# A change to a kernel

A Trainium2 kernel in Tile for eight cores. Each change is traced through the code before it is run; then its result is given, and at the end why.

## The inputs

From the reference program:

~~~python
D_MODEL = 1024
BATCH = 1
SEQ = 512
DEPTH = 2
MEM_LEN = 256
D_FF = 2816
D_CONV = 512
CONV_WIDTH = 31
D_SGU = 512
SGU_GROUPS = 4
SGU_CHUNK = 128
SGU_GROUP_DIM = D_SGU // SGU_GROUPS
NSA_HEADS = 8
NSA_KV_GROUPS = 2
NSA_HEADS_PER_GROUP = NSA_HEADS // NSA_KV_GROUPS
NSA_HEAD_DIM = 64
CMP_LEN = 32
CMP_STRIDE = 16
SEL_BLOCK = 64
TOP_N = 16
WINDOW = 512
Q_BLOCK = 128
X_HEADS = 4
X_HEAD_DIM = 128
N_BRANCHES = 3
NEG_INF = -1e30
FORCE_SCORE = 1e4
EPS = 1e-6
COLS_CONV = 2 * D_CONV
COLS_SGU = 2 * D_SGU
COLS_Q = NSA_HEADS * NSA_HEAD_DIM
COLS_KV = 3 * 2 * NSA_KV_GROUPS * NSA_HEAD_DIM
COLS_NSA_GATE = NSA_HEADS * 3
COLS_MERGE = N_BRANCHES * D_MODEL
IN_COLS = COLS_CONV + COLS_SGU + COLS_Q + COLS_KV + COLS_NSA_GATE + COLS_MERGE
SPLITS = [COLS_CONV,
          COLS_CONV + COLS_SGU,
          COLS_CONV + COLS_SGU + COLS_Q,
          COLS_CONV + COLS_SGU + COLS_Q + COLS_KV,
          COLS_CONV + COLS_SGU + COLS_Q + COLS_KV + COLS_NSA_GATE]
~~~

The reference program's inputs, by name, type and shape, before any split over the cores:

~~~text
x: bfloat16 [1, 512, 1024]
mem: bfloat16 [1, 256, 1024]
norm_ffn1: bfloat16 [2, 1024]
ffn1_wi: bfloat16 [2, 1024, 5632]
ffn1_wo: bfloat16 [2, 2816, 1024]
norm_mix: bfloat16 [2, 1024]
w_in: bfloat16 [2, 1024, 6424]
conv_w: bfloat16 [2, 31, 512]
conv_b: bfloat16 [2, 512]
conv_ln_g: bfloat16 [2, 512]
conv_ln_b: bfloat16 [2, 512]
conv_out: bfloat16 [2, 512, 1024]
sgu_norm: bfloat16 [2, 512]
sgu_ws: bfloat16 [2, 4, 128, 128]
sgu_b: bfloat16 [2, 4, 128]
sgu_out: bfloat16 [2, 512, 1024]
nsa_q_norm: bfloat16 [2, 64]
nsa_k_norm: bfloat16 [2, 3, 64]
cmp_pe: bfloat16 [2, 2, 32, 64]
cmp_w1: bfloat16 [2, 2, 2048, 64]
cmp_w2: bfloat16 [2, 2, 64, 64]
nsa_out: bfloat16 [2, 512, 1024]
w_out: bfloat16 [2, 1024, 1024]
norm_xattn: bfloat16 [2, 1024]
mem_norm: bfloat16 [2, 1024]
xq: bfloat16 [2, 1024, 512]
xkv: bfloat16 [2, 1024, 1024]
xq_norm: bfloat16 [2, 128]
xk_norm: bfloat16 [2, 128]
xo: bfloat16 [2, 512, 1024]
norm_ffn2: bfloat16 [2, 1024]
ffn2_wi: bfloat16 [2, 1024, 5632]
ffn2_wo: bfloat16 [2, 2816, 1024]
~~~

## The kernel

This version passes the check below. Parts that the changes do not touch are left out, as marked.

~~~python
import ml_dtypes
import numpy as np
import concourse.bass as bass
from concourse import mybir
from concourse.kernels.custom_comms.mesh import (
    tile_mesh_allgather_device,
    tile_mesh_alltoall_device,
)
A = mybir.ActivationFunctionType
OP = mybir.AluOpType
AX = mybir.AxisListType
BF = mybir.dt.bfloat16
HF = mybir.dt.float16
# ... lines 14 to 20 left out
L = 2
T = 512
TH = 256
TS = 32
EPS = 1e-6
NEG = -1e30
# ... lines 27 to 39 left out
def _tables():
    ident = np.eye(128, dtype=np.float32)
    s = np.arange(128)
    dmask = np.where(s[None, :] > s[:, None], NEG, 0.0).astype(np.float32)
# ... lines 44 to 50 left out
    tab = np.concatenate([ident, dmask, triu, cm, id2, valid], 1)
# ... lines 52 to 58 left out
def kernel(tc, ins, outs):
    nc = tc.nc
    V, S, PE, G = nc.vector, nc.scalar, nc.tensor, nc.gpsimd
    gate = [None]
    def dma(out, in_):
        i_ = nc.sync.dma_start(out=out, in_=in_)
        if gate[0] is not None:
            tc.add_manual_dep(i_.ins, gate[0].ins.name,
# ... lines 67 to 70 left out
    tab_d = nc.inline_tensor(tab_np.astype(ml_dtypes.bfloat16), name="tabs")
    rows_d = nc.inline_tensor(rows_np.astype(np.float16), name="alibi_rows")
    pid = nc.sync.partition_id()
    pools = {}
    import contextlib
    with contextlib.ExitStack() as st:
        def sb(name, bufs=1):
            return st.enter_context(tc.sbuf_pool(name=name, bufs=bufs))
# ... lines 79 to 100 stand in the diff
            t_ = rq.tile([128, n], F32, name="rqt", tag=f"rqt{n}")[:P]
            V.tensor_scalar(xe, x, scale, eps, op0=OP.mult, op1=OP.add)
            V.tensor_scalar(out.bitcast(I32), xe.bitcast(I32), -0.5, RS_M, op0=OP.mult, op1=OP.add)
            V.scalar_tensor_tensor(t_, out, RS_S, out, op0=OP.mult, op1=OP.mult)
            V.tensor_tensor(t_, t_, xe, op=OP.mult)
            V.scalar_tensor_tensor(t_, t_, RS_A, t_, op0=OP.add, op1=OP.mult)
            V.scalar_tensor_tensor(out, t_, RS_B, out, op0=OP.add, op1=OP.mult)
        def ST(h):
            return h
        def bc(ap_, axis, shape):
            return ap_.unsqueeze(axis).to_broadcast(shape)
        tab = cp.tile([128, 4 * 128 + 64 + 4], BF, name="tab")
        dma(out=tab[:], in_=tab_d[:, :])
        ident, dmask, triu = tab[:, 0:128], tab[:, 128:256], tab[:, 256:384]
        cmask, id2, validb = tab[:, 384:512], tab[:, 512:576], tab[:, 576:580]
        id16 = cp.tile([128, 128], HF, name="id16")
        V.tensor_copy(id16[:], ident)
        id32 = cp.tile([128, 128], F32, name="id32")
        V.tensor_copy(id32[:], ident)
        ones_d = cp.tile([128, 128], BF, name="ones_d")
        V.memset(ones_d[:], 1.0 / 16)
        ones_x = cp.tile([128, 128], BF, name="ones_x")
        V.memset(ones_x[:], 1.0)
        ones_c = cp.tile([128, 128], BF, name="ones_c")
        V.memset(ones_c[:], 1.0 / 512)
        hT = [stp.tile([128, 8, TS], F32, name=f"hT{h}") for h in range(2)]
        xin = [xp.tile([TS, 1024], BF, name=f"xin{h}", tag=f"nall{h}") for h in range(2)]
        for h in range(2):
            dma(out=xin[h][:], in_=ins["x"][0, bass.ds(pid * TS + h * TH, TS), :])
        G1R = (("norm_ffn1", 8), ("norm_mix", 8), ("norm_xattn", 8), ("mem_norm", 8),
               ("norm_ffn2", 8), ("xq_norm", 1), ("xk_norm", 1))
        G2R = (("conv_ln_g", 8), ("conv_ln_b", 8), ("conv_b", 1), ("nsa_q_norm", 1), ("nsa_k_norm", 3))
        gT = [{} for _ in range(L)]
        for l in range(L):
            for key, rws, width in (("a", G1R, 128), ("b", G2R, 64)):
                nrow = sum(r for _, r in rws)
                raw = cp.tile([nrow, width], BF, name=f"graw{key}{l}")
                o = 0
                for nm, r in rws:
                    src = ins[nm][l]
                    if nm == "nsa_k_norm":
# ... lines 142 to 145 left out
                pt = small16(f"gps{key}{l}", BF)
                PE.transpose(pt[:width, :nrow], raw[:, :], ident[:nrow, :nrow])
                gt = cp.tile([width, nrow], F32, name=f"gT{key}{l}")
                V.tensor_copy(gt[:], pt[:width, :nrow])
                o = 0
                for nm, r in rws:
                    gT[l][nm] = gt[:, o:o + r]
                    o += r
            kg8 = cp.tile([64, 3], F32, name=f"kg8{l}")
            V.tensor_scalar(kg8[:], gT[l]["nsa_k_norm"], 8.0, None, op0=OP.mult)
            gT[l]["kg8"] = kg8
            xqk = cp.tile([128, 2], F32, name=f"xqk{l}")
            V.tensor_scalar(xqk[:, 0:1], gT[l]["xq_norm"], 1.0, None, op0=OP.mult)
            V.tensor_scalar(xqk[:, 1:2], gT[l]["xk_norm"], float(128 ** 0.5), None, op0=OP.mult)
            gT[l]["xqk"] = xqk
        def load_ffn(l, which):
            wi = wp.tile([128, 8, 704], BF, name=f"wi{which}_{l}", tag="wi", bufs=2)
            wo = wp.tile([128, 3, 1024], BF, name=f"wo{which}_{l}", tag="wo", bufs=2)
# ... lines 164 to 173 left out
        def load_mid(l):
            w = {}
            win = ins["w_in"]
            wch = wp.tile([128, 8, 704], BF, name=f"wch{l}", tag="wch")
            wtk = wp.tile([128, 8, 387], BF, name=f"wtk{l}", tag="wtk")
# ... lines 179 to 197 left out
            cw2 = wp.tile([64, 2, 64], BF, name=f"cw2_{l}", tag="cw2")
            dma(out=cw2[:], in_=ins["cmp_w2"][l].rearrange("i j d -> j i d"))
            pe = wp.tile([64, 64], BF, name=f"pe{l}", tag="pe")
            dma(out=pe[:], in_=ins["cmp_pe"][l].rearrange("i l d -> (i l) d"))
            cwr = wp.tile([16, 128], BF, name=f"cwr{l}", tag="cwr")
# ... lines 203 to 205 left out
            wsr = wp.tile([128, 128], BF, name=f"wsr{l}", tag="wsr")
            dma(out=wsr[:], in_=ins["sgu_ws"][l, bass.ds(pid // 2, 1)].rearrange("a t s -> (a t) s"))
            sbr = wp.tile([1, 128], BF, name=f"sbr{l}", tag="sbr")
            dma(out=sbr[:], in_=ins["sgu_b"][l, bass.ds(pid // 2, 1), :])
            sgn = wp.tile([128, 64], BF, name=f"sgn{l}", tag="sgn")
# ... lines 211 to 213 left out
        def load_cw1(l, w):
            cw1 = wp.tile([128, 32, 64], BF, name=f"cw1_{l}", tag="cw1")
            for i in range(2):
                dma(out=cw1[i * 64:(i + 1) * 64], in_=ins["cmp_w1"][l, i].rearrange("(l d) j -> d l j", d=64))
            w["cw1"] = cw1
        def load_mid_b(l, w):
            w3 = wp.tile([128, 3, 4, 1024], BF, name=f"w3_{l}", tag="w3")
            xo = wp.tile([128, 4, 1024], BF, name=f"xo{l}", tag="xo")
            for i, nm in enumerate(("conv_out", "sgu_out", "nsa_out", "xo")):
                t_ = w3[:, i] if i < 3 else xo[:]
                for kk in range(0, 4, 2):
                    dma(out=t_[:, kk:kk + 2, :], in_=ins[nm][l, kk * 128:(kk + 2) * 128, :].rearrange("(k p) n -> p k n", p=128))
                w[nm] = t_
            wout = wp.tile([128, 8, 1024], BF, name=f"wout{l}", tag="wout")
# ... lines 228 to 230 left out
            xq = wp.tile([128, 8, 512], BF, name=f"xq{l}", tag="xq")
# ... lines 232 to 234 left out
        def prep_mid(l, w):
            pt = small16(f"cwps{l}", BF)
            PE.transpose(pt[:, 0:16], w["cwr"][:, :], ident[:16, :16])
            cwT = wp.tile([128, 16], F32, name=f"cwT{l}", tag="cwT")
            V.tensor_copy(cwT[:], pt[:, 0:16])
            cdg = wp.tile([128, 16, 64], BF, name=f"cdg{l}", tag="cdg")
            for i in range(16):
                V.tensor_scalar(cdg[:, i, :], id2, cwT[:, i:i + 1], None, op0=OP.mult)
            w["cdg"] = cdg
            pt = small16(f"wsps{l}", BF)
            PE.transpose(pt[:, 0:128], w["wsr"][:, :], ident)
            wsT = wp.tile([128, 128], BF, name=f"wsT{l}", tag="wsT")
            V.tensor_tensor(wsT[:], pt[:, 0:128], triu, op=OP.mult)
            w["wsT"] = wsT
            pt = small16(f"peps{l}", BF)
            PE.transpose(pt[:64, 0:64], w["pe"][:, :], ident[:64, :64])
            peT = wp.tile([128, 32], BF, name=f"peT{l}", tag="peT")
            for i in range(2):
                V.tensor_copy(peT[i * 64:(i + 1) * 64], pt[:64, i * 32:(i + 1) * 32])
            pb = [small(f"pebps{l}{i}") for i in range(2)]
            for i in range(2):
                for q in range(32):
                    mm(pb[i][:64, 0:1], w["cw1"][i * 64:(i + 1) * 64, q, :], peT[i * 64:(i + 1) * 64, q:q + 1], q == 0, q == 31)
            peb = wp.tile([64, 2], F32, name=f"peb{l}", tag="peb")
            for i in range(2):
                V.tensor_copy(peb[:, i:i + 1], pb[i][:64, 0:1])
            w["peb"] = peb
        qT = stp.tile([66, T], HF, name="qT")
        kT = [stp.tile([66, T], HF, name=f"kT{i}") for i in range(2)]
        kcT = stp.tile([66, 32], HF, name="kcT")
        V.memset(qT[64:66, :], 1.0)
        qA = stp.tile([128, T], HF, name="qA")
        kA = [stp.tile([128, T], HF, name=f"kA{i}") for i in range(2)]
        kcA = stp.tile([128, 32], HF, name="kcA")
        for i in range(2):
            dma(out=kT[i][64:66, :], in_=rows_d[bass.ds(pid, 1), :, 0:512].rearrange("a r n -> (a r) n"))
# ... lines 271 to 278 left out
        for h in range(2):
            pt = small16(f"xps{h}", BF)
            for ct in range(8):
                PE.transpose(pt[:, ct * TS:(ct + 1) * TS], xin[h][:, ct * 128:(ct + 1) * 128], ident[:TS, :TS])
            V.tensor_copy(hT[h][:].rearrange("p c t -> p (c t)"), pt[:, 0:8 * TS])
        def norm_shard(h, g, tok=False, hl=False):
            sq = ap.tile([128, 8, TS], HF, name="sq", tag=f"sq{h}")
            S.activation(sq[:], hT[h][:], A.Square, scale=0.125)
            hg = ap.tile([128, 8, TS], F32, name="hg", tag=f"hg{h}")
            V.tensor_tensor(hg[:], hT[h][:], bc(g, 2, [128, 8, TS]), op=OP.mult)
            p = small("nps")
            for ct in range(8):
                mm(p[:, 0:TS], ones_d[:], sq[:, ct, :], ct == 0, ct == 7)
            rs = sm.tile([128, TS], F32, name="rs", tag="rs")
            rsq(rs[:], p[:, 0:TS], EPS)
            def view(t_):
                return t_[:].rearrange("p (t c) -> p c t", c=8) if tok else t_[:].rearrange("p (c t) -> p c t", c=8)
            n = xp.tile([128, 8 * TS], HF, name="nsh", tag=f"nsh{h}")
            if not hl:
                V.tensor_tensor(view(n), hg[:], bc(rs[:], 1, [128, 8, TS]), op=OP.mult)
                return n, None
            V.tensor_tensor(hg[:], hg[:], bc(rs[:], 1, [128, 8, TS]), op=OP.mult)
            S.copy(view(n), hg[:])
            nl = xp.tile([128, 8 * TS], HF, name="nshl", tag=f"nshl{h}")
            V.tensor_tensor(view(nl), hg[:], view(n), op=OP.subtract)
            return n, nl
        def ag_norm(h, g, tok=False, lo=None):
            n, nl = norm_shard(h, g, tok, lo is not None)
            na = xp.tile([128, 8, 8 * TS], HF, name="nall", tag=f"nall{h}")
            tile_mesh_allgather_device(tc, na[:], n[:], "R P F -> S P R F", replica_groups=RG, stream=ST(h))
            res = [na[:]]
            if lo is not None:
                tile_mesh_allgather_device(tc, lo[:, h], nl[:], "R P F -> S P R F", replica_groups=RG, stream=ST(h))
                res.append(lo[:, h])
            if tok:
                return [r.rearrange("p r (t c) -> p (r t) c", c=8) for r in res]
            return [r.rearrange("p r (c t) -> p r c t", c=8) for r in res]
        first = []
        def ffn(h, na, wi, wo, xl=None):
            hl = xl is not None
            hh = ap.tile([128, 3, TH], HF, name="hh", tag=f"hh{h}")
            hs = [hh]
            if hl:
                hs.append(xp.tile([128, 3, TH], HF, name="hhl", tag=f"ys{h}"))
            for m, (o, sz) in enumerate(MT):
                p = bank("ffp")
                for half in range(2):
                    for k in range(8):
# ... lines 327 to 336 stand in the diff
                else:
                    V.tensor_tensor(u[:sz], u[:sz], p[:sz, TH:2 * TH], op=OP.mult)
                    S.copy(hh[:sz, m, :], u[:sz])
                    V.tensor_tensor(hs[1][:sz, m, :], u[:sz], hh[:sz, m, :], op=OP.subtract)
            if hl:
                ys, yr = xl[h]
            else:
                ys = xp.tile([128, 8, 8, TS], HF, name="ys", tag=f"ys{h}")[:]
                yr = xp.tile([128, 8, 8 * TS], HF, name="yr", tag=f"yr{h}")[:]
            for cp_ in range(4):
                p = bank("fyp")
                for e in range(2):
                    ct = 2 * cp_ + e
                    for m, (o, sz) in enumerate(MT):
                        for i, h_ in enumerate(hs):
                            mm(p[:, e * TH:(e + 1) * TH], wo[:sz, m, ct * 128:(ct + 1) * 128], h_[:sz, m, :],
# ... lines 353 to 359 left out
            tile_mesh_alltoall_device(tc, yr, ys.rearrange("p s c t -> p s (c t)"), replica_groups=RG, stream=ST(h))
            hf = hT[h][:].rearrange("p c t -> p (c t)")
            if hl:
                for w_ in (4, 2, 1):
                    V.tensor_tensor(yr[:, 0:w_], yr[:, 0:w_], yr[:, w_:2 * w_], op=OP.add)
                V.scalar_tensor_tensor(hf, yr[:, 0], 0.25, hf, op0=OP.mult, op1=OP.add)
            else:
                p = small("yrp")
                for r in range(8):
                    mm(p[:, 0:8 * TS], id16[:], yr[:, r, :], r == 0, r == 7)
                V.scalar_tensor_tensor(hf, p[:, 0:8 * TS], 0.25, hf, op0=OP.mult, op1=OP.add)
        def mix_gates(h, na, w):
            gs = mixs[h][:, 0]
            for b in range(3):
                p = bank("gp")
                for k in range(8):
                    mm(p[:, 0:TH], w["ch"][:, k, 320 + b * 128:448 + b * 128], na[0][:, :, k], k == 0, k == 7)
                S.activation(gs[:, :, b, :], p[:, 0:TH].rearrange("p (s t) -> p s t", s=8), A.Tanh, scale=0.5)
            gr = mixr[h][:, 0]
# ... lines 379 to 387 stand in the diff
            V.scalar_tensor_tensor(out, th[:P, 0:n], 1.0, x, op0=OP.add, op1=OP.mult)
        def put_qk(dst, dA, cs, src, gain, hl, is_q):
            if not hl:
                V.tensor_scalar(dst[0:64, cs], src, gain, None, op0=OP.mult)
                return
            S.activation(dA[0:64, cs], src, A.Copy, scale=gain)
            if is_q:
                S.activation(dst[0:64, cs], src, A.Copy, scale=gain)
                V.scalar_tensor_tensor(dA[64:128, cs], src, gain, dA[0:64, cs], op0=OP.mult, op1=OP.subtract)
            else:
                S.activation(dA[64:128, cs], src, A.Copy, scale=gain)
                V.scalar_tensor_tensor(dst[0:64, cs], src, gain, dA[0:64, cs], op0=OP.mult, op1=OP.subtract)
        def mix_in(l, h, na, w):
            r = {}
            t0 = h * TH
# ... lines 403 to 409 stand in the diff
            for j in range(2):
                tt = 2 * h + j
                p = bank("tkp")
# ... lines 413 to 426 stand in the diff
                    V.tensor_tensor(gate[:, j, 0:1], gate[:, j, 0:1], validb[:, 0:1], op=OP.mult)
                S.copy(vtk[:, tt].rearrange("p a d -> p (a d)"), p[:, 195:323])
                gelu2(vg[:, j, :], p[:, 323:387], 128, 64)
                vsq = ap.tile([128, 64], F32, name="vsq", tag="vsq")
                S.activation(vsq[:], vg[:, j, :], A.Square, accum_out=vss[:, j:j + 1])
            r["gate"] = gate
            vsa = xp.tile([128, 8, 2], F32, name="vsa", tag=f"vsa{h}")
            tile_mesh_allgather_device(tc, vsa[:], vss[:], "R P F -> S P R F", replica_groups=RG, stream=ST(h))
            r["vg"], r["vsa"] = vg, vsa
            cs = slice(t0, t0 + TH)
            for i, (dst, dA, gain) in enumerate(((qT, qA, g["nsa_q_norm"]), (kT[0], kA[0], g["kg8"][:, 1:2]), (kT[1], kA[1], g["kg8"][:, 2:3]))):
                pt = small("qkps")
                for j in range(2):
                    PE.transpose(pt[:64, j * 128:(j + 1) * 128], qk[:, j, i, :], id32[:])
                put_qk(dst, dA, cs, pt[:64, 0:256], gain, hl, i == 0)
            pa = bank("pa")
            for e in range(2):
                for k in range(8):
# ... lines 445 to 451 stand in the diff
            pu = bank("pu")
            for k in range(8):
                for i, n_ in enumerate(na):
                    mm(pu[:64, 0:TH], w["ch"][:, k, 256:320], n_[:, :, k], k == 0 and i == 0, k == 7 and i == nn - 1)
            ug = ap.tile([64, TH], F32, name="ug", tag=f"ug{h}")
            gelu2(ug[:], pu[:64, 0:TH], 64, TH)
            r["ug"] = ug
            return r
        def mix_branch(l, h, r, w):
            g = gT[l]
            t0 = h * TH
# ... lines 463 to 465 left out
            pc = [small(f"cps{i}") for i in range(2)]
            for i in range(2):
                for q in range(32):
                    st_ = 16 * b0 + q
                    mm(pc[i][:64, 0:nb], w["cw1"][i * 64:(i + 1) * 64, q, :], kvc[i * 64:(i + 1) * 64, st_:st_ + 16 * (nb - 1) + 1:16], q == 0, q == 31)
            hid = sm.tile([64, 2, 16], F32, name="hid", tag="hid")
            cth = sm.tile([64, 2, 16], F32, name="cmt", tag="cmt")
            hb = sm.tile([64, 2, 16], HF, name="hb", tag="hb")
            for i in range(2):
                V.tensor_scalar(hid[:, i, 0:nb], pc[i][:64, 0:nb], w["peb"][:, i:i + 1], None, op0=OP.add)
                S.activation(cth[:, i, 0:nb], hid[:, i, 0:nb], A.Tanh, scale=0.5)
                V.scalar_tensor_tensor(hb[:, i, 0:nb], cth[:, i, 0:nb], 1.0, hid[:, i, 0:nb], op0=OP.add, op1=OP.mult)
            pk = small("ckp")
            for i in range(2):
                mm(pk[:nb, i * 64:(i + 1) * 64], hb[:, i, 0:nb], w["cw2"][:, i, :])
            V.tensor_scalar(vc[h][:nb, :], pk[:nb, 64:128], 0.5, None, op0=OP.mult)
            ksq = sm.tile([16, 64], F32, name="ksq", tag="ksq")
            kss = sm.tile([16, 1], F32, name="kss", tag="kss")
            S.activation(ksq[:nb], pk[:nb, 0:64], A.Square, accum_out=kss[:nb])
            krs = sm.tile([16, 1], F32, name="krs", tag="krs")
            rsq(krs[:nb], kss[:nb], 4 * 64 * EPS)
            kcn = sm.tile([16, 64], F32, name="kcn", tag="kcn")
            V.tensor_scalar(kcn[:nb], pk[:nb, 0:64], krs[:nb], None, op0=OP.mult)
            pt = small("kcps")
            PE.transpose(pt[:64, 0:nb], kcn[:nb, :], id32[:nb, :nb])
            put_qk(kcT, kcA, slice(b0, b0 + nb), pt[:64, 0:nb], g["kg8"][:, 0:1], hl, False)
            nbt = b0 + nb
            for j in range(2):
# ... lines 494 to 528 stand in the diff
                        V.tensor_copy(pTs[i][:, 0:ln], pt2[:, 0:ln])
                    else:
                        S.copy(pTs[i][:, 0:ln], pt2[:, 0:ln])
# ... lines 532 to 538 stand in the diff
                first = True
                for hh_ in range(h + 1):
                    mm(po[:64, 0:128], vc[hh_][:NBLK[hh_], :], pTc[:NBLK[hh_], hh_, :], first, False)
                    first = False
                for i in range(2):
                    for s_ in range(tt + 1):
                        mm(po[:64, 0:128], vtk[:, s_, i, :], pTs[i][:, s_ * 128:(s_ + 1) * 128], False, i == 1 and s_ == tt)
                S.copy(bs[:, 4 * j:4 * j + 4, 2, :], po[:64, 0:128].rearrange("p (s t) -> p s t", s=4))
            pcv = bank("pcv")
            for i in range(16):
                mm(pcv[:64, 0:TH], w["cdg"][:, i, :], hp[:, t0 + 2 * i:t0 + 2 * i + TH], i == 0, i == 15)
            V.tensor_scalar(bs[:, :, 0, :], pcv[:64, 0:TH].rearrange("p (s t) -> p s t", s=8), 0.5, g["conv_b"], op0=OP.mult, op1=OP.add)
            vst = sm.tile([128, 2], F32, name="vst", tag="vst")
            V.tensor_reduce(vst[:], r["vsa"][:].rearrange("p r j -> p j r"), axis=AX.X, op=OP.add)
            vrs = sm.tile([128, 2], F32, name="vrs", tag="vrs")
# ... lines 554 to 560 stand in the diff
            V.scalar_tensor_tensor(bs[:, :, 1, :], r["ug"][:].rearrange("p (s t) -> p s t", s=8), 0.5,
                                   pm[:64, 0:TH].rearrange("p (s t) -> p s t", s=8), op0=OP.mult, op1=OP.mult)
            br = mixr[h][0:64, 1].rearrange("p r (b t) -> p r b t", b=3)
            tile_mesh_alltoall_device(tc, mixr[h][0:64, 1], bs.rearrange("p s b t -> p s (b t)"),
                                      replica_groups=RG, stream=ST(h))
            return br
        def mix_out(l, h, br, gr, w):
            g = gT[l]
            xc = br[:, :, 0, :]
            p = small("lnp")
            for r_ in range(8):
                mm(p[:64, 0:TS], ones_c[0:64, 0:64], br[:, r_, 0, :], r_ == 0, r_ == 7)
            xm = ap.tile([64, 8, TS], F32, name="xm", tag=f"hg{h}")
            mu = sm.tile([64, TS], F32, name="mu", tag="mu")
            V.tensor_copy(mu[:], p[:64, 0:TS])
            V.tensor_tensor(xm[:], xc, bc(mu[:], 1, [64, 8, TS]), op=OP.subtract)
            sq = ap.tile([64, 8, TS], HF, name="lsq", tag=f"sq{h}")
            S.activation(sq[:], xm[:], A.Square, scale=0.125)
            p2 = small("lnp2")
            for r_ in range(8):
                mm(p2[:64, 0:TS], ones_c[0:64, 0:64], sq[:, r_, :], r_ == 0, r_ == 7)
            rs = sm.tile([64, TS], F32, name="lrs", tag="lrs")
            rsq(rs[:], p2[:64, 0:TS], EPS, 64.0)
# ... lines 584 to 592 stand in the diff
                    eng = S.copy if e == 0 else V.tensor_copy
                    eng(bx[e * 64:(e + 1) * 64, b], br[:, e::2, b, :])
            gv = gr.rearrange("p c (b t) -> p c b t", b=3)
            ms = ap.tile([128, 2, 8, TS], F32, name="ms", tag=f"ms{h}")
            for b, nm in enumerate(("conv_out", "sgu_out", "nsa_out")):
                p = bank("yp")
                for ct in range(8):
                    for k in range(4):
                        mm(p[:, ct * TS:(ct + 1) * TS], w[nm][:, k, ct * 128:(ct + 1) * 128], bx[:, b, k, :], k == 0, k == 3)
                V.scalar_tensor_tensor(ms[:, min(b, 1)], gv[:, :, b, :], 1.0, p[:, 0:8 * TS].rearrange("p (c t) -> p c t", c=8),
# ... lines 603 to 609 stand in the diff
                for k in range(8):
                    mm(p[:, ct * TS:(ct + 1) * TS], w["w_out"][:, k, ct * 128:(ct + 1) * 128], mb[:, k, :], k == 0, k == 7)
            hf = hT[h][:].rearrange("p c t -> p (c t)")
            V.scalar_tensor_tensor(hf, p[:, 0:8 * TS], 0.5, hf, op0=OP.mult, op1=OP.add)
        def xattn(l, h, w):
            g = gT[l]
            hl = l == 0
            KT, KL, VM = mem[l]
            ns = [n_[:].rearrange("p (c t) -> p c t", c=8) for n_ in norm_shard(h, g["norm_xattn"], hl=hl) if n_ is not None]
            p = bank("xqp")
            for hd in range(4):
                for k in range(8):
                    for i, n_ in enumerate(ns):
                        mm(p[:, hd * TS:(hd + 1) * TS], w["xq"][:, k, hd * 128:(hd + 1) * 128], n_[:, k, :],
                           k == 0 and i == 0, k == 7 and i == len(ns) - 1)
            sq = ap.tile([128, 128], HF, name="xsq", tag=f"xsq{h}")
            S.activation(sq[:], p[:, 0:128], A.Square, scale=0.125)
            p2 = small("xn")
            mm(p2[:, 0:128], ones_x[:], sq[:])
            rs = sm.tile([128, 128], F32, name="xrs", tag="xrs")
            rsq(rs[:], p2[:, 0:128], 128 * EPS, 64.0)
            qx = ap.tile([128, 128], HF, name="qx", tag=f"qx{h}")
            if hl:
                V.scalar_tensor_tensor(rs[:], p[:, 0:128], g["xqk"][:, 0:1], rs[:], op0=OP.mult, op1=OP.mult)
                S.copy(qx[:], rs[:])
                ql = ap.tile([128, 128], HF, name="ql", tag=f"ql{h}")
                V.tensor_tensor(ql[:], rs[:], qx[:], op=OP.subtract)
            else:
                V.scalar_tensor_tensor(qx[:], p[:, 0:128], g["xqk"][:, 0:1], rs[:], op0=OP.mult, op1=OP.mult)
            s_ = small("xs")
            for hd in range(4):
                o_ = s_[hd * 32:(hd + 1) * 32, 0:256]
                c_ = slice(hd * TS, (hd + 1) * TS)
                mm(o_, qx[:, c_], KT[:, hd, :], True, not hl)
                if hl:
                    mm(o_, ql[:, c_], KT[:, hd, :], False, False)
# ... lines 646 to 652 stand in the diff
            V.reciprocal(ri[:], su[:])
            dg = ap.tile([128, 128], HF, name="xdg", tag=f"xdg{h}")
            V.tensor_scalar(dg[:], ident, ri[:], None, op0=OP.mult)
# ... lines 656 to 662 stand in the diff
                for m in range(2):
                    mm(po[:, hd * TS:(hd + 1) * TS], VM[:, m, hd, :], pT[:, m * 128 + hd * TS:m * 128 + (hd + 1) * TS], m == 0, m == 1)
            oT = ap.tile([128, 128], HF, name="xoT", tag=f"xoT{h}")
            V.tensor_copy(oT[:], po[:, 0:128])
            py = bank("xyp")
            for ct in range(8):
                for hd in range(4):
                    mm(py[:, ct * TS:(ct + 1) * TS], w["xo"][:, hd, ct * 128:(ct + 1) * 128], oT[:, hd * TS:(hd + 1) * TS], hd == 0, hd == 3)
# ... lines 671 to 673 left out
        def mem_prep():
            sc = wp.tile([128, 8, 1024], BF, name="memscr", tag="wout")
            sc2 = wp.tile([128, 4096], BF, name="memscr2", tag="xq")
            sc3 = wp.tile([128, 2048], BF, name="memscr3", tag="cw1")
            memn = sc[:, 0:4].rearrange("p a n -> p (a n)").bitcast(F32).rearrange("p (m d) -> p m d", m=2)
            kva = sc[:, 0:4].rearrange("p a n -> p (a n)").bitcast(F32).rearrange("p (r m) -> p r m", r=8)
            mT = sc[:, 4:8].rearrange("p a n -> p (a n)").bitcast(F32).rearrange("p (c m) -> p c m", c=8)
            memr = sc2[:, 0:2048].rearrange("p (m d) -> p m d", m=2)
            mlo = sc2[:, 0:2048].bitcast(HF).rearrange("p (c m) -> p c m", c=8)
            mhi = sc2[:, 2048:4096].bitcast(HF).rearrange("p (c m) -> p c m", c=8)
            xkvs = [sc3[:, 1024 * l:1024 * (l + 1)].rearrange("p (k n) -> p k n", k=8) for l in range(L)]
            dma(out=memr, in_=ins["mem"][0].rearrange("(m p) d -> p m d", p=128))
            for l in range(L):
                dma(out=xkvs[l], in_=ins["xkv"][l].rearrange("(k p) n -> p k n", p=128))
            mss = sm.tile([128, 2], F32, name="mss", tag="mss")
            for m in range(2):
                sq = xp.tile([128, 1024], BF, name="memsq", tag=f"yr{m}")
                S.activation(sq[:], memr[:, m, :], A.Square, accum_out=mss[:, m:m + 1])
            mrs = sm.tile([128, 2], F32, name="mrs", tag="mrs")
            rsq(mrs[:], mss[:], EPS, 1.0 / 1024)
            for m in range(2):
                V.tensor_scalar(memn[:, m, :], memr[:, m, :], mrs[:, m:m + 1], None, op0=OP.mult)
            for c4 in range(0, 8, 2):
                pt = small("memps")
                for c in range(2):
                    for m in range(2):
                        PE.transpose(pt[:, c * 256 + m * 128:c * 256 + (m + 1) * 128], memn[:, m, (c4 + c) * 128:(c4 + c + 1) * 128], id32[:])
                S.copy(mT[:, c4:c4 + 2, :].rearrange("p c m -> p (c m)"), pt[:, 0:512])
            for l in range(L):
                for c in range(8):
                    gm = gT[l]["mem_norm"][:, c:c + 1]
                    S.activation(mhi[:, c, :], mT[:, c, :], A.Copy, scale=gm)
                    if l == 0:
                        V.scalar_tensor_tensor(mlo[:, c, :], mT[:, c, :], gm, mhi[:, c, :], op0=OP.mult, op1=OP.subtract)
                p = small("kvp")
                mm_ = [mhi, mlo] if l == 0 else [mhi]
# ... lines 710 to 716 stand in the diff
                KL = stp.tile([128, 4, 256], HF, name=f"KL{l}") if l == 0 else None
# ... lines 718 to 728 stand in the diff
                    S.copy(KT[:, hd, :], rs[:])
                    if l == 0:
                        V.tensor_tensor(KL[:, hd, :], rs[:], KT[:, hd, :], op=OP.subtract)
                for m in range(2):
                    pt = small("vmps")
                    for hd in range(4):
                        PE.transpose(pt[:, hd * 128:(hd + 1) * 128], kva[:, 4 + hd, m * 128:(m + 1) * 128], id32[:])
# ... lines 736 to 742 stand in the diff
        fl = [f.rearrange("p a n -> p (a n)").bitcast(F32) for f in fl]
        xl = [(fl[2 * h].rearrange("p (s c t) -> p s c t", s=8, c=8), fl[2 * h + 1].rearrange("p (s n) -> p s n", s=8)) for h in range(2)]
# ... lines 745 to 774 stand in the diff
                wffn[1, 1] = load_ffn(1, 1)
            elif (name, l) == ("m2", 0):
                wm[1] = load_mid(1)
                load_cw1(1, wm[1])
            elif (name, l) == ("m3", 0):
                load_mid_b(1, wm[1])
            elif (name, l) == ("f2", 0):
# ... lines 782 to 787 stand in the diff
            pt = small16("ops", BF)
            for ct in range(8):
                PE.transpose(pt[:TS, ct * 128:(ct + 1) * 128], hb[:, ct, :], ident)
            S.copy(oo[:], pt[:TS, :])
            oa = wp.tile([TS, 8, 1024], BF, name="oa", tag=("wout", "w3")[h])
            tile_mesh_allgather_device(tc, oa[:], oo[:], "R P F -> S P R F", replica_groups=RG, stream=ST(h))
            dma(out=outs[0][0, h * TH:(h + 1) * TH, :].rearrange("(r p) d -> p r d", p=TS), in_=oa[:])
        seq = [(nm, f, l) for l in range(L) for nm, f in (("f1", f1), ("m1", m1), ("m2", m2), ("m3", m3), ("f2", f2))]
        LAG = 1
        for i in range(len(seq) + LAG):
            if i < len(seq):
                nm, f, l = seq[i]
                if (nm, l) == ("m3", 0):
                    pass
                f(l, 0)
            if i >= LAG:
# ... lines 804 to 811 stand in the diff
~~~

## The check

Each version is built for the chip and then run in the instruction-level simulator with its race detector on. The run must end, and the outputs must be finite and agree with the reference within bounds. A version can fail by a data race, a semaphore race, a deadlock, NaN or inf, wrong values, a read of memory that it has not written, or a refusal by the build. The simulator fills memory that was never written with NaN and refuses most reads of bytes that still belong to an earlier tile. Tile gives a tile its slot at its first write; tiles of one tag take their slots in the order in which the code first writes them, while other ready work may be reordered; a deadlock over slots is found when the kernel is built. The race detector takes semaphore waits and drains, with what follows from them, as order. Queue order serves between TensorE's matmuls and transposes, except in the row-tile case below; on another engine it does not order a compute instruction's write after an earlier compute instruction's read, whatever the distance. It also counts as data races, when nothing orders them, two engines on one PSUM bank and 32-partition quadrant, reads included; two matmuls from different row tiles of one tiling mode into one bank and quadrant; and two Pool instructions in which different Q7 cores both read or both write the same 16 partitions, the cores being counted from each operand's start partition. A wait on an engine's compute instruction covers its earlier compute instructions. Most reads of SBUF or PSUM bytes last written under another tensor's name are refused, padding included.

## Change 1, to the kernel above

~~~diff
--- before.py
+++ after.py
@@ -79,22 +79,25 @@
         cp = sb("const")
         wp = sb("weights")
         stp = sb("state")
-        ap = sb("act", 1)
+        cur = [0]
+        class Half:
+            def __init__(self, pool):
+                self.pool = pool
+            def tile(self, shape, dt, name, tag, **kw):
+                return self.pool.tile(shape, dt, name=name, tag=f"{tag}_{cur[0]}", **kw)
+        ap = Half(sb("act", 1))
         xp = sb("xchg", 1)
-        sm = sb("small", 2)
-        rq = sb("rsqrt", 1)
-        ps_mm = st.enter_context(tc.psum_pool(name="ps_mm", bufs=3))
-        ps_s = st.enter_context(tc.psum_pool(name="ps_s", bufs=1))
-        ps_t = st.enter_context(tc.psum_pool(name="ps_t", bufs=1))
-        ps_x = st.enter_context(tc.psum_pool(name="ps_x", bufs=2))
+        sm = Half(sb("small", 1))
+        rq = Half(sb("rsqrt", 1))
+        ps = Half(st.enter_context(tc.psum_pool(name="ps", bufs=4)))
         def mm(out, lhsT, rhs, start=True, stop=True):
             return PE.matmul(out, lhsT=lhsT, rhs=rhs, start=start, stop=stop)
         def bank(name):
-            return ps_mm.tile([128, 512], F32, name=name, tag="mm")
+            return ps.tile([128, 512], F32, name=name, tag="b")
         def small(name, dt=F32):
-            return ps_x.tile([128, 512], F32, name=name, tag="sm")
+            return ps.tile([128, 512], F32, name=name, tag="b")
         def small16(name, dt=HF):
-            return ps_x.tile([128, 1024], dt, name=name, tag="sm")
+            return ps.tile([128, 1024], dt, name=name, tag="b")
         def rsq(out, x, eps, scale=1.0):
             P, n = out.shape[0], out.shape[1]
             xe = rq.tile([128, n], F32, name="rqx", tag=f"rqx{n}")[:P]
@@ -327,10 +330,10 @@
                         for i, n_ in enumerate(na):
                             mm(p[:sz, half * TH:(half + 1) * TH], wi[:, k, half * 352 + o:half * 352 + o + sz],
                                n_[:, :, k, :], k == 0 and i == 0, k == 7 and i == len(na) - 1)
-                th = ap.tile([128, TH], F32, name="th", tag="th", bufs=2)
+                th = ap.tile([128, TH], F32, name="th", tag="th")
                 i_ = S.activation(th[:sz], p[:sz, 0:TH], A.Tanh, scale=0.5)
                 first.append(i_)
-                u = ap.tile([128, TH], F32, name="u", tag="u", bufs=2)
+                u = ap.tile([128, TH], F32, name="u", tag="u")
                 V.scalar_tensor_tensor(u[:sz], th[:sz], 1.0, p[:sz, 0:TH], op0=OP.add, op1=OP.mult)
                 if not hl:
                     V.tensor_tensor(hh[:sz, m, :], u[:sz], p[:sz, TH:2 * TH], op=OP.mult)
@@ -379,9 +382,9 @@
             tile_mesh_alltoall_device(tc, gr, gs.rearrange("p s b t -> p s (b t)"), replica_groups=RG, stream=ST(h))
             return gr
         def gelu2(out, x, P, n):
-            x2 = ap.tile([128, 256], F32, name="gx2", tag="th", bufs=2)
+            x2 = ap.tile([128, 256], F32, name="gx2", tag="th")
             S.activation(x2[:P, 0:n], x, A.Square)
-            inner = ap.tile([128, 256], F32, name="gin", tag="u", bufs=2)
+            inner = ap.tile([128, 256], F32, name="gin", tag="u")
             V.scalar_tensor_tensor(inner[:P, 0:n], x2[:P, 0:n], 1.0 / 0.044715, x, op0=OP.add, op1=OP.mult)
             th = x2
             S.activation(th[:P, 0:n], inner[:P, 0:n], A.Tanh, scale=float(np.sqrt(2 / np.pi) * 0.044715))
@@ -403,7 +406,7 @@
             g = gT[l]
             hl = l == 0
             nn = len(na)
-            qk = ap.tile([128, 2, 3, 64], F32, name="qk", tag="qk")
+            qk = ap.tile([128, 2, 3, 64], F32, name="qk", tag=f"ms{h}")
             gate = sm.tile([128, 2, 3], F32, name="gate", tag=f"gate{h}")
             vg = ap.tile([128, 2, 64], F32, name="vg", tag=f"vg{h}")
             vss = sm.tile([128, 2], F32, name="vss", tag=f"vss{h}")
@@ -413,14 +416,14 @@
                 for k in range(8):
                     for i, n_ in enumerate(na):
                         mm(p[:, 0:387], n_[:, j * 128:(j + 1) * 128, k], w["tk"][:, k, :], k == 0 and i == 0, k == 7 and i == nn - 1)
-                sq = ap.tile([128, 3, 64], F32, name="qsq", tag="qsq")
+                sq = ap.tile([128, 3, 64], F32, name="qsq", tag=f"ug{h}")
                 S.activation(sq[:].rearrange("p a d -> p (a d)"), p[:, 0:192], A.Square)
-                ss = sm.tile([128, 3], F32, name="qss", tag="qss")
+                ss = sm.tile([128, 3], F32, name="qss", tag="qss", bufs=2)
                 V.tensor_reduce(ss[:], sq[:], axis=AX.X, op=OP.add)
-                rs = sm.tile([128, 3], F32, name="qrs", tag="qrs")
+                rs = sm.tile([128, 3], F32, name="qrs", tag="qrs", bufs=2)
                 rsq(rs[:], ss[:], 64 * EPS)
                 V.tensor_tensor(qk[:, j], p[:, 0:192].rearrange("p (a d) -> p a d", a=3), bc(rs[:], 2, [128, 3, 64]), op=OP.mult)
-                tg = sm.tile([128, 3], F32, name="tg", tag="tg")
+                tg = sm.tile([128, 3], F32, name="tg", tag="tg", bufs=2)
                 S.activation(tg[:], p[:, 192:195], A.Tanh, scale=0.5)
                 V.tensor_scalar(gate[:, j, :], tg[:], 0.5, 0.5, op0=OP.mult, op1=OP.add)
                 if tt == 0:
@@ -445,7 +448,7 @@
                     for i, n_ in enumerate(na):
                         mm(pa[:, e * TH:(e + 1) * TH], w["ch"][:, k, e * 128:(e + 1) * 128], n_[:, :, k], k == 0 and i == 0, k == 7 and i == nn - 1)
             S.copy(kvc[:, t0:t0 + TH], pa[:, 0:TH])
-            th = ap.tile([128, TH], F32, name="cth", tag="u", bufs=2)
+            th = ap.tile([128, TH], F32, name="cth", tag="u")
             S.activation(th[0:64], pa[64:128, TH:2 * TH], A.Tanh, scale=0.5)
             V.scalar_tensor_tensor(hp[0:64, 30 + t0:30 + t0 + TH], th[0:64], 1.0, pa[0:64, TH:2 * TH], op0=OP.add, op1=OP.mult)
             V.scalar_tensor_tensor(hp[64:128, 29 + t0:29 + t0 + TH], th[0:64], 1.0, pa[0:64, TH:2 * TH], op0=OP.add, op1=OP.mult)
@@ -494,35 +497,36 @@
                 tt = 2 * h + j
                 ln = (tt + 1) * 128
                 q_ = qT[:, tt * 128:(tt + 1) * 128]
-                ps = ps_s.tile([128, 2, 512], F32, name="sc", tag="sc")
+                sc = [bank("sc") for _ in range(2)]
                 for i in range(2):
-                    mm(ps[:, i, 0:ln], q_, kT[i][:, 0:ln], True, False)
+                    mm(sc[i][:, 0:ln], q_, kT[i][:, 0:ln], True, False)
                     if hl:
-                        mm(ps[:, i, 0:ln], qA[:, tt * 128:(tt + 1) * 128], kA[i][:, 0:ln], False, False)
-                    mm(ps[:, i, tt * 128:ln], ident, dmask, False, True)
+                        mm(sc[i][:, 0:ln], qA[:, tt * 128:(tt + 1) * 128], kA[i][:, 0:ln], False, False)
+                    mm(sc[i][:, tt * 128:ln], ident, dmask, False, True)
                 pcs = small("scc")
                 mm(pcs[:, 0:nbt], q_, kcT[:, 0:nbt], True, False)
                 if hl:
                     mm(pcs[:, 0:nbt], qA[:, tt * 128:(tt + 1) * 128], kcA[:, 0:nbt], False, False)
                 mm(pcs[:, 0:nbt], ident, cmask[:, tt * 32:tt * 32 + nbt], False, True)
-                nm = sm.tile([128, 3], F32, name="nm", tag="nm")
-                V.tensor_reduce(nm[:, 1:3], ps[:, :, 0:ln], axis=AX.X, op=OP.max, negate=True)
+                nm = sm.tile([128, 3], F32, name="nm", tag="nm", bufs=2)
+                for i in range(2):
+                    V.tensor_reduce(nm[:, 1 + i:2 + i], sc[i][:, 0:ln], axis=AX.X, op=OP.max, negate=True)
                 V.tensor_reduce(nm[:, 0:1], pcs[:, 0:nbt], axis=AX.X, op=OP.max, negate=True)
-                su = sm.tile([128, 3], F32, name="su", tag="su")
-                pr = [ap.tile([128, 512], HF, name="pr", tag="pr", bufs=3) for _ in range(2)]
-                prc = ap.tile([128, 32], HF, name="prc", tag="prc", bufs=2)
+                su = sm.tile([128, 3], F32, name="su", tag="su", bufs=2)
+                pr = [ap.tile([128, 512], HF, name="pr", tag="pr", bufs=2) for _ in range(2)]
+                prc = ap.tile([128, 32], HF, name="prc", tag="prc")
                 S.activation(prc[:, 0:nbt], pcs[:, 0:nbt], A.Exp, bias=nm[:, 0:1], accum_out=su[:, 0:1])
                 for i in range(2):
-                    S.activation(pr[i][:, 0:ln], ps[:, i, 0:ln], A.Exp, bias=nm[:, 1 + i:2 + i], accum_out=su[:, 1 + i:2 + i])
-                ws = sm.tile([128, 3], F32, name="ws", tag="ws")
+                    S.activation(pr[i][:, 0:ln], sc[i][:, 0:ln], A.Exp, bias=nm[:, 1 + i:2 + i], accum_out=su[:, 1 + i:2 + i])
+                ws = sm.tile([128, 3], F32, name="ws", tag="ws", bufs=2)
                 V.reciprocal(ws[:], su[:])
                 V.tensor_tensor(ws[:], ws[:], r["gate"][:, j, :], op=OP.mult)
-                dg = ap.tile([128, 3, 128], HF, name="dg", tag="dg", bufs=2)
+                dg = ap.tile([128, 3, 128], HF, name="dg", tag="dg")
                 for i in range(3):
                     V.tensor_scalar(dg[:, i, :], ident, ws[:, i:i + 1], None, op0=OP.mult)
-                pTs = [ap.tile([128, 512], HF, name="pTs", tag="pTs", bufs=3) for _ in range(2)]
+                pTs = [ap.tile([128, 512], HF, name="pTs", tag="pTs", bufs=2) for _ in range(2)]
                 for i in range(2):
-                    pt2 = ps_t.tile([128, 512], F32, name="pT", tag="pT")
+                    pt2 = bank("pT")
                     for s_ in range(tt + 1):
                         mm(pt2[:, s_ * 128:(s_ + 1) * 128], pr[i][:, s_ * 128:(s_ + 1) * 128], dg[:, 1 + i, :])
                     if i == 0:
@@ -532,7 +536,7 @@
                 ptc = small("pTc")
                 for hh_ in range(h + 1):
                     mm(ptc[:NBLK[hh_], hh_ * 128:(hh_ + 1) * 128], prc[:, BLK0[hh_]:BLK0[hh_] + NBLK[hh_]], dg[:, 0, :])
-                pTc = ap.tile([16, 2, 128], HF, name="pTcs", tag="pTcs", bufs=2)
+                pTc = ap.tile([16, 2, 128], HF, name="pTcs", tag="pTcs")
                 for hh_ in range(h + 1):
                     V.tensor_copy(pTc[:NBLK[hh_], hh_, :], ptc[:NBLK[hh_], hh_ * 128:(hh_ + 1) * 128])
                 po = small("po")
@@ -554,7 +558,7 @@
             rsq(vrs[:], vst[:], 4 * EPS, 1.0 / 512)
             pm = small("pmix")
             for j in range(2):
-                vn = ap.tile([128, 64], HF, name="vn", tag="vn", bufs=2)
+                vn = ap.tile([128, 64], HF, name="vn", tag="vn")
                 V.scalar_tensor_tensor(vn[:], r["vg"][:, j, :], vrs[:, j:j + 1], w["sgn"][:], op0=OP.mult, op1=OP.mult)
                 mm(pm[:64, j * 128:(j + 1) * 128], vn[:], w["wsT"][:], True, False)
                 mm(pm[:64, j * 128:(j + 1) * 128], ones_x[0:1, 0:64], w["sbr"][0:1, :], False, True)
@@ -584,9 +588,9 @@
             V.tensor_tensor(xm[:], xm[:], bc(rs[:], 1, [64, 8, TS]), op=OP.mult)
             V.tensor_tensor(xm[:], xm[:], bc(g["conv_ln_g"], 2, [64, 8, TS]), op=OP.mult)
             V.tensor_tensor(xm[:], xm[:], bc(g["conv_ln_b"], 2, [64, 8, TS]), op=OP.add)
-            th = ap.tile([64, 8, TS], F32, name="lth", tag="th", bufs=2)
+            th = ap.tile([64, 8, TS], F32, name="lth", tag="th")
             S.activation(th[:], xm[:], A.Tanh, scale=0.5)
-            bx = ap.tile([128, 3, 4, TS], HF, name="bx", tag=f"bx{h}")
+            bx = ap.tile([128, 3, 4, TS], HF, name="bx", tag="dg")
             for e in range(2):
                 V.scalar_tensor_tensor(bx[e * 64:(e + 1) * 64, 0], th[:, e::2, :], 1.0, xm[:, e::2, :], op0=OP.add, op1=OP.mult)
                 for b in range(1, 3):
@@ -603,7 +607,7 @@
                                        op0=OP.add, op1=OP.mult)
                 if b == 1:
                     V.scalar_tensor_tensor(ms[:, 0], ms[:, 0], 0.5, ms[:, 1], op0=OP.mult, op1=OP.add)
-            mb = ap.tile([128, 8, TS], HF, name="mb", tag=f"mb{h}")
+            mb = ap.tile([128, 8, TS], HF, name="mb", tag=f"hh{h}")
             V.tensor_tensor(mb[:], ms[:, 0], ms[:, 1], op=OP.add)
             p = bank("wop")
             for ct in range(8):
@@ -646,7 +650,7 @@
                     mm(o_, qx[:, c_], KL[:, hd, :], False, True)
             nm = sm.tile([128, 1], F32, name="xnm", tag="xnm")
             V.tensor_reduce(nm[:], s_[:, 0:256], axis=AX.X, op=OP.max, negate=True)
-            pr = ap.tile([128, 256], HF, name="xpr", tag=f"xpr{h}")
+            pr = ap.tile([128, 256], HF, name="xpr", tag="pr", bufs=2)
             su = sm.tile([128, 1], F32, name="xsu", tag="xsu")
             S.activation(pr[:], s_[:, 0:256], A.Exp, bias=nm[:], accum_out=su[:])
             ri = sm.tile([128, 1], F32, name="xri", tag="xri")
@@ -656,7 +660,7 @@
             pt = small("xpt")
             for m in range(2):
                 mm(pt[:, m * 128:(m + 1) * 128], pr[:, m * 128:(m + 1) * 128], dg[:])
-            pT = ap.tile([128, 256], HF, name="xpT", tag=f"xpT{h}")
+            pT = ap.tile([128, 256], HF, name="xpT", tag="pTs", bufs=2)
             V.tensor_copy(pT[:], pt[:, 0:256])
             po = small("xo")
             for hd in range(4):
@@ -710,7 +714,7 @@
                 for k in range(8):
                     for i, m_ in enumerate(mm_):
                         mm(p[:, 0:256], xkvs[l][:, k, :], m_[:, k, :], k == 0 and i == 0, k == 7 and i == len(mm_) - 1)
-                kvs = ap.tile([128, 256], F32, name="kvs", tag="th", bufs=2)
+                kvs = ap.tile([128, 256], F32, name="kvs", tag="th")
                 S.copy(kvs[:], p[:, 0:256])
                 tile_mesh_allgather_device(tc, kva, kvs[:], "R P F -> S P R F", replica_groups=RG, stream=None)
                 KT = stp.tile([128, 4, 256], HF, name=f"KT{l}")
@@ -718,11 +722,11 @@
                 VM = stp.tile([128, 2, 4, 128], HF, name=f"VM{l}")
                 for hd in range(4):
                     src = kva[:, hd, :]
-                    sq = ap.tile([128, 256], HF, name="kmsq", tag="pTs", bufs=3)
+                    sq = ap.tile([128, 256], HF, name="kmsq", tag="pTs", bufs=2)
                     S.activation(sq[:], src, A.Square, scale=0.125)
                     p2 = small("kmn")
                     mm(p2[:, 0:256], ones_x[:], sq[:])
-                    rs = ap.tile([128, 256], F32, name="kmrs", tag="u", bufs=2)
+                    rs = ap.tile([128, 256], F32, name="kmrs", tag="u")
                     for c in range(2):
                         rsq(rs[:, c * 128:(c + 1) * 128], p2[:, c * 128:(c + 1) * 128], 128 * EPS, 64.0)
                     V.scalar_tensor_tensor(rs[:], src, gT[l]["xqk"][:, 1:2], rs[:], op0=OP.mult, op1=OP.mult)
@@ -736,7 +740,10 @@
                     S.copy(VM[:, m].rearrange("p h d -> p (h d)"), pt[:, 0:512])
                 mem[l] = (KT, KL, VM)
         lo_t = wp.tile([128, 2, 8, 8 * TS], HF, name="nlo", tag="wi", bufs=2)
-        na = [ag_norm(h, gT[0]["norm_ffn1"], lo=lo_t) for h in range(2)]
+        na = [None] * 2
+        for h in range(2):
+            cur[0] = h
+            na[h] = ag_norm(h, gT[0]["norm_ffn1"], lo=lo_t)
         xs3 = wp.tile([128, 6, 2048], BF, name="xscr3", tag="w3")
         xs1 = wp.tile([128, 2, 2048], BF, name="xscr1", tag="xo")
         fl = [xs3[:, 0:2], xs3[:, 2:4], xs3[:, 4:6], xs1[:]]
@@ -745,30 +752,40 @@
         wm = [None, None]
         rr, gr, br, mixs, mixr = [None] * 2, [None] * 2, [None] * 2, [None] * 2, [None] * 2
         def f1(l, h):
+            cur[0] = h
             ffn(h, na[h], *wffn[l, 1], xl=xl if l == 0 else None)
             if (l, h) == (0, 0):
                 gate[0] = first[0]
                 wm[0] = load_mid(0)
             na[h] = ag_norm(h, gT[l]["norm_mix"], True, lo=lo_t if l == 0 else None)
         def m1(l, h):
+            cur[0] = h
             mixs[h] = xp.tile([128, 2, 8, 3, TS], HF, name="mixs", tag=f"ys{h}")
             mixr[h] = xp.tile([128, 2, 8, 3 * TS], HF, name="mixr", tag=f"yr{h}")
             rr[h] = mix_in(l, h, na[h], wm[l])
             gr[h] = mix_gates(h, na[h], wm[l])
         def m2(l, h):
+            cur[0] = h
             br[h] = mix_branch(l, h, rr[h], wm[l])
         def m3(l, h):
+            cur[0] = h
             mix_out(l, h, br[h], gr[h], wm[l])
             xattn(l, h, wm[l])
             na[h] = ag_norm(h, gT[l]["norm_ffn2"])
         def f2(l, h):
+            cur[0] = h
             ffn(h, na[h], *wffn[l, 2])
             if l == 0:
                 na[h] = ag_norm(h, gT[1]["norm_ffn1"])
             else:
                 final(h)
         def hook(name, l):
+            cur[0] = 1
             if (name, l) == ("f1", 0):
+                mem_prep()
+                load_cw1(0, wm[0])
+                gate[0] = None
+                prep_mid(0, wm[0])
                 load_mid_b(0, wm[0])
                 wffn[0, 2] = load_ffn(0, 2)
             elif (name, l) == ("m1", 0):
@@ -782,6 +799,7 @@
                 prep_mid(1, wm[1])
                 wffn[1, 2] = load_ffn(1, 2)
         def final(h):
+            cur[0] = h
             hb = ap.tile([128, 8, TS], BF, name="hbf", tag=f"sq{h}")
             V.tensor_copy(hb[:], hT[h][:])
             oo = xp.tile([TS, 1024], BF, name="oo", tag=f"nall{h}")
@@ -804,8 +822,3 @@
                 nm, f, l = seq[i - LAG]
                 f(l, 1)
                 hook(nm, l)
-            if i == 0:
-                mem_prep()
-                load_cw1(0, wm[0])
-                gate[0] = None
-                prep_mid(0, wm[0])
~~~

### Trace

1. Hunks in order.
   - Pools: `ap`, `sm`, `rq` and one PSUM pool are wrapped in `Half`, which appends `_{cur[0]}` to the tag. `xp`, `wp`, `stp` and `cp` stay plain. PSUM becomes tag `b_0`/`b_1` with 4 bufs each.
   - `ffn`, `gelu2`, `cth`, `lth`, `kvs`, `kmrs`: tags `th` and `u` drop `bufs=2`.
   - `mix_in`: `qk` moves to `ms{h}`, `qsq` to `ug{h}`; `qss`, `qrs`, `tg` get bufs 2.
   - `mix_branch`: the two-bank `ps` tile becomes two `bank("sc")` tiles; the max is taken per bank; `pr` and `pTs` get bufs 2, while `prc`, `dg`, `pTcs` and `vn` get 1.
   - `mix_out`: `bx` goes to `dg`, `mb` to `hh{h}`. `xattn`: `xpr` goes to `pr`, `xpT` to `pTs`.
   - `mem_prep`: `kmsq` gets bufs 2.
   - Stage functions set `cur[0]`.
   - `mem_prep()`, `load_cw1(0, ...)`, `gate[0] = None` and `prep_mid(0, ...)` move from the `if i == 0` block into `hook("f1", 0)`.

2. PSUM space. Each tile is [128,512] F32 or [128,1024] of 2 bytes, 2048 bytes a partition, one bank. Two tags of 4 bufs make 8 banks, and the Trainium skill's PSUM page gives 8 banks per partition. It fits exactly.

3. Can four banks per half lock up in `mix_branch`? For one `j` the order is sc0, sc1, pcs, pT(0), pT(1), pTc, po. pT(1) is the fifth and needs a bank back from an earlier tile, such as sc0, whose last reader is `S.activation(pr[i][:, 0:ln], sc[i][:, 0:ln], A.Exp, ...)` with i=0. That needs `nm`, computed before any pT. sc1 is released by the i=1 Exp and pcs by the `prc` Exp, so pTc and po find banks too. The next `j` takes banks freed by the copies out of pT. No bank waits on something later, so this closes.

4. Do the single-buffer `th` and `u` lock? In `ffn`, trip m=0 writes `th`, then `u`, and reads both before trip m=1's first write. In `gelu2`, `x2` takes `th` and `inner` takes `u`; both are finished inside the call, and `cth` takes `u` after the calls for `vg`. Each holder's last access precedes the next holder in code and by data depends on nothing later.

5. Retagged tiles. `qk` (`ms0_0`) is last read by the `PE.transpose(... qk[:, j, i, :] ...)` calls in `mix_in`; `ms` first appears in `mix_out`. `qsq` is reduced before `ug` is written in the same call. `bx` takes `dg` after `mix_branch` is done with it. `mb` takes `hh{h}` after that half's `ffn`. `vn` with one buffer is read by the j=0 matmul before the j=1 write. Partition counts smaller than 128 share the slot sized to the largest tile, and each reader addresses its own tile. None of these is a cycle.

6. The split max. `nm[:, 1 + i:2 + i]` receives `sc[i][:, 0:ln]` reduced over X, one [128,1] value for each i. Formerly [128,2,ln] was reduced to [128,2]. The values are equal, and each instruction has a single PSUM input. The operands are legal on the Vector engine.

7. The moved block, by order of first write. The loop with `LAG = 1` gives:
   - i=0: `f1(0,0)`. Formerly `mem_prep`, `load_cw1` and `prep_mid` followed here.
   - i=1: `m1(0,0)`, then `f1(0,1)`, then `hook("f1",0)`, which now holds `mem_prep`.
   - i=2: `m2(0,0)`, then `m1(0,1)`.
   - i=3: `m3(0,0)`, and so on.

   So `m1(0,0)` now precedes `mem_prep`. Does it need anything from there? `mix_in` and `mix_gates` use `w["tk"]` and `w["ch"]`; `load_mid(0)` is called in `f1(0,0)`, and the printed uses do not touch `cw1`, `cdg` or `mem`. By data it is fine.

8. Which single-buffer tags do both `mem_prep` and `m1(0,0)` take? `xp = sb("xchg", 1)` is not wrapped. `mem_prep` writes `sq = xp.tile([128, 1024], BF, name="memsq", tag=f"yr{m}")`, so m=0 takes `yr0`. `m1(0,0)` makes `mixr[h] = xp.tile(..., tag=f"yr{h}")`, also `yr0`. Its first write is in `mix_gates`: `tile_mesh_alltoall_device(tc, gr, gs..., ...)` with `gr = mixr[h][:, 0]`. At layer 0, `f1` takes `ys, yr = xl[h]`, so it makes no tile of tag `yr0`. The order on `yr0` was memsq, then mixr[0]; it is now mixr[0], then memsq.

9. When does mixr[0] release `yr0`? Its later accesses are the alltoall into `mixr[h][0:64, 1]` at the end of `mix_branch(0,0)`, and the reads of `br` and `gr` in `mix_out(0,0)`. Hence memsq for m=0 cannot be written until `m2(0,0)` and part of `m3(0,0)` have run.

10. Does `m2(0,0)` need `mem_prep`? Its first matmuls read `w["cw1"][i * 64:(i + 1) * 64, q, :]`. That tile has tag `cw1` in `wp`, one buffer, without a `bufs` override. `mem_prep` takes the same tag first: `sc3 = wp.tile([128, 2048], BF, name="memscr3", tag="cw1")`, written by `dma(out=xkvs[l], ...)`. The weight load therefore waits for sc3's release, after the `mm(p[:, 0:256], xkvs[l][:, k, :], m_[:, k, :], ...)` of both layers. Those need `mhi`, hence `mT`, `memn`, `mrs` and `mss`. `mss[:, 0:1]` is the `accum_out` of the Square that writes memsq m=0.

11. The ring: memsq(0) waits for `yr0`, held by mixr[0]; mixr[0] waits for the branch alltoall; its source `bs[:, ..., 2, :]` comes from `po`, which uses `vc[h]`, from `pk`, `hb`, `hid` and `pc`, which reads `cw1`; `cw1` waits for sc3; sc3 waits for the xkv matmuls; these wait for memsq(0). Could reordering break it? No: tiles of one tag keep the code's order of first write, and every other link is a data dependence. Before the change memsq(0) was first on `yr0`, so the ring was open.

12. Remaining places. The moved `gate[0] = None` lets DMAs issued through `dma` between `f1(0,0)` and the hook depend on `first[0]`, an early activation of `f1(0,0)`; that is no cycle. Whether doubled act and small tags exceed SBUF cannot be summed, since parts are left out; growth is offset by halved bufs.

13. Weighing: the slot ring is certain on every schedule, and it is met while slots are assigned, before the simulator runs. No data race or wrong value was found ahead of it. The forecast is a deadlock reported at the build, between `memsq` on `yr0` and `cw1` behind `memscr3`.

Verdict before the run: it deadlocks (chance of passing: 3 in 100).

### Result

The version deadlocked.

~~~text
concourse.bass_interp.DeadlockException: Deadlock detected!
Tile cwr1_2662 (needed by I-2663, InstMemset from kernel.py::206) is waiting for a slot of tag 'cwr' of pool 'weights' (bufs=1); all of that tag's slots are held by cwr0_532.
Tile cw1_0_1356 (needed by I-1357, InstDMACopy from kernel.py::64) is waiting for a slot of tag 'cw1' of pool 'weights' (bufs=1); all of that tag's slots are held by memscr3_1028.
Tile xq0_1473 (needed by I-1474, InstDMACopy from kernel.py::64) is waiting for a slot of tag 'xq' of pool 'weights' (bufs=1); all of that tag's slots are held by memscr2_1027.
Tile cw2_1_2658 (needed by I-2659, InstDMACopy from kernel.py::64) is waiting for a slot of tag 'cw2' of pool 'weights' (bufs=1); all of that tag's slots are held by cw2_0_528.
Tile pe1_2660 (needed by I-2661, InstDMACopy from kernel.py::64) is waiting for a slot of tag 'pe' of pool 'weights' (bufs=1); all of that tag's slots are held by pe0_530.
Tile sgn1_2670 (needed by I-2671, InstDMACopy from kernel.py::64) is waiting for a slot of tag 'sgn' of pool 'weights' (bufs=1); all of that tag's slots are held by sgn0_540.
Tile wi1_1_1940 (needed by I-1942, InstDMACopy from kernel.py::64) is waiting for a slot of tag 'wi' of pool 'weights' (bufs=2); all of that tag's slots are held by nlo_238, wi2_0_1476.
Tile wo2_1_3667 (needed by I-3672, InstDMACopy from kernel.py::64) is waiting for a slot of tag 'wo' of pool 'weights' (bufs=2); all of that tag's slots are held by wo1_1_1941, wo2_0_1477.
Tile w3_1_3253 (needed by I-3255, InstDMACopy from kernel.py::64) is waiting for a slot of tag 'w3' of pool 'weights' (bufs=1); all of that tag's slots are held by w3_0_1458.
Tile xo1_3254 (needed by I-3261, InstDMACopy from kernel.py::64) is waiting for a slot of tag 'xo' of pool 'weights' (bufs=1); all of that tag's slots are held by xo0_1459.
[cut]
~~~

## Trying a fix

Step 11 found this ring: cw1_0_1356 waits for memscr3_1028 and xq0_1473 for memscr2_1027, and the cut message prints no `yr0` line. memsq needs a slot free at the hook; `yr1` is, since `mixr[1]` comes later, so the moved block stays.

~~~diff
--- before.py
+++ after.py
@@ -692,5 +692,5 @@
             mss = sm.tile([128, 2], F32, name="mss", tag="mss")
             for m in range(2):
-                sq = xp.tile([128, 1024], BF, name="memsq", tag=f"yr{m}")
+                sq = xp.tile([128, 1024], BF, name="memsq", tag="yr1")
                 S.activation(sq[:], memr[:, m, :], A.Square, accum_out=mss[:, m:m + 1])
             mrs = sm.tile([128, 2], F32, name="mrs", tag="mrs")
~~~

Both `memsq` tiles now precede `mixr[1]` on `yr1`; `f1(0,1)` uses `xl` and takes no such tile. The second Square waits only for the first, so the scratch tiles and then `cw1` are released. Each `memsq` needs 2048 bytes a partition, below the 3072 of `mixr`, so the slot does not grow. Risks are a second ring hidden by the cut message, the SBUF total, and the new order of collectives; none is visible in the printed code. Chance of passing: 77 in 100.

The patched version passed the check.

The pass confirms that moving `memsq` opens the ring and that the SBUF total fits; the patched version was not run on a chip. The patch cures the fault and keeps the moved block. It gives up the separate slots of the two `memsq` tiles. "The second Square waits only for the first" holds of the slot alone: it also reads `memr`, which a DMA loads. Of the two waits that the try names, only that of `cw1_0_1356` is a link of step 11's ring; `xq0_1473` waits for `memscr2`, another scratch tile of the stuck `mem_prep`, and `xq` is first read in `xattn`, after `mix_out` has read `mixr[0]`.

## Why change 1 failed

The deciding rule is that tiles of one tag are first written in code order, and it comes from the check's text. Before the change, `mem_prep()` stood in the `if i == 0` block, ahead of `m1(0,0)`, so `memsq` with m=0 was first on `yr0` and gave the slot up before `mixr[0]` took it.

On a chip. The build stops while the instructions are being ordered, so no program exists and nothing reaches a chip.

The trace in hindsight. The forecast was right, and by the real cause. Steps 8 to 11 decided it, and they hold. The recounts hold too: 2 tags of 4 banks make 8, pT(1) is the fifth bank of a trip, and the hook first runs at i=1. The message shows the `cw1` link; the `yr0` link rests on the code and on the one-line repair that passes. Step 12 left the SBUF sum open over unprinted parts; the patched version, with the same pools, settles that it fits. No run showed a second fault.

To carry over. When a block that allocates is moved later, list each tag it shares with the code now ahead of it, and where its tile must wait for a slot of that tag, ask whether the last accesses of the tiles that hold the slots need anything the moved block produces, including loads queued behind its scratch tiles.
